# Semaphore accounting for the overflow rounds' result gathers, across the GpSimd, Scalar and Vector engines

A Trainium2 kernel in raw Bass, reviewed for correctness before it was run.

## The reference

~~~python
import math
import jax
import jax.numpy as jnp
from jax import lax
import numpy as np
D_MODEL = 1024
BATCH = 1
SEQ = 128
DEPTH = 2
DEC_BATCH = 1
DEC_SEQ = 256
PAST_LEN = 128
GRID_W = 64
EPS = 1e-6
NEG_INF = -1e30
N_HEADS = 8
N_KV_HEADS = 2
GQA_GROUP = N_HEADS // N_KV_HEADS
HEAD_DIM = 64
ATTN_WIDTH = N_HEADS * HEAD_DIM
KV_WIDTH = N_KV_HEADS * HEAD_DIM
WINDOW = 128
BLOCK = 128
ROPE_THETA = 10000.0
SSD_HEADS = 8
SSD_HEADDIM = 64
SSD_WIDTH = SSD_HEADS * SSD_HEADDIM
SSD_GROUPS = 2
D_STATE = 64
BC_WIDTH = SSD_GROUPS * D_STATE
D_CONV = 5
CHUNK = 128
XBC_WIDTH = SSD_WIDTH + 2 * BC_WIDTH
MIX_WIDTH = ATTN_WIDTH + SSD_WIDTH
IN_WIDTH = ATTN_WIDTH + 2 * KV_WIDTH + XBC_WIDTH + SSD_WIDTH + 2 * SSD_HEADS
N_EXPERTS = 16
N_EXPERT_GROUPS = 4
EXPERTS_PER_GROUP = N_EXPERTS // N_EXPERT_GROUPS
TOP_K = 2
D_FF = 256
kernel_name = 'hybrid_diffusion_ssd_swa_moe_step'
def rmsnorm(x, w):
    xf = x.astype(jnp.float32)
    y = xf * lax.rsqrt(jnp.mean(xf * xf, axis=-1, keepdims=True) + EPS)
    return (y * w.astype(jnp.float32)).astype(x.dtype)
def adaln(cvec, w_ada_l, b_ada_l):
    m = jax.nn.silu(cvec) @ w_ada_l + b_ada_l
    return jnp.split(m[:, None, :], 6, axis=-1)
def modulate(h, shift, scale):
    return h * (1 + scale) + shift
def axial_rope_tables(n_tokens, dtype):
    rows = n_tokens // GRID_W
    row = jnp.broadcast_to(jnp.arange(rows, dtype=jnp.float32)[:, None], (rows, GRID_W)).reshape(-1)
    col = jnp.broadcast_to(jnp.arange(GRID_W, dtype=jnp.float32)[None, :], (rows, GRID_W)).reshape(-1)
    n_freq = HEAD_DIM // 4
    inv_freq = jnp.power(ROPE_THETA, -jnp.arange(n_freq, dtype=jnp.float32) / n_freq)
    ang = jnp.concatenate([row[:, None] * inv_freq, col[:, None] * inv_freq], axis=-1)
    return jnp.cos(ang).astype(dtype), jnp.sin(ang).astype(dtype)
def apply_rope(x, cos, sin):
    half = HEAD_DIM // 2
    x1, x2 = x[..., :half], x[..., half:]
    c = cos[None, :, None, :]
    s = sin[None, :, None, :]
    return jnp.concatenate([x1 * c - x2 * s, x1 * s + x2 * c], axis=-1)
def depthwise_conv_centred(u, w, b):
    pad = (D_CONV - 1) // 2
    y = lax.conv_general_dilated(u, w[:, None, :].astype(u.dtype), window_strides=(1,),
                                 padding=[(pad, pad)], dimension_numbers=('NWC', 'WIO', 'NWC'),
                                 feature_group_count=u.shape[-1])
    return y + b.astype(u.dtype)
def project(h, w_in_l, conv_w_l, conv_b_l):
    b, l, _ = h.shape
    p = h @ w_in_l
    o1 = ATTN_WIDTH
    o2 = o1 + KV_WIDTH
    o3 = o2 + KV_WIDTH
    o4 = o3 + XBC_WIDTH
    o5 = o4 + SSD_WIDTH
    q = p[..., :o1].reshape(b, l, N_HEADS, HEAD_DIM)
    k = p[..., o1:o2].reshape(b, l, N_KV_HEADS, HEAD_DIM)
    v = p[..., o2:o3].reshape(b, l, N_KV_HEADS, HEAD_DIM)
    xbc = jax.nn.silu(depthwise_conv_centred(p[..., o3:o4], conv_w_l, conv_b_l))
    z = p[..., o4:o5]
    dt_raw = p[..., o5:].reshape(b, l, 2, SSD_HEADS)
    xs = xbc[..., :SSD_WIDTH].reshape(b, l, SSD_HEADS, SSD_HEADDIM)
    rep = SSD_HEADS // SSD_GROUPS
    bm = jnp.repeat(xbc[..., SSD_WIDTH:SSD_WIDTH + BC_WIDTH].reshape(b, l, SSD_GROUPS, D_STATE), rep, axis=2)
    cm = jnp.repeat(xbc[..., SSD_WIDTH + BC_WIDTH:].reshape(b, l, SSD_GROUPS, D_STATE), rep, axis=2)
    return q, k, v, xs, bm, cm, z, dt_raw
def segsum(a):
    t = a.shape[-1]
    cs = jnp.cumsum(a, axis=-1)
    seg = cs[..., :, None] - cs[..., None, :]
    mask = jnp.tril(jnp.ones((t, t), dtype=bool))
    return jnp.where(mask, seg, -jnp.inf)
def ssd_scan(xs, dt, a, bm, cm, init_state):
    b, l, h, p = xs.shape
    nc = l // CHUNK
    f32 = jnp.float32
    x = (xs.astype(f32) * dt[..., None]).reshape(b, nc, CHUNK, h, p)
    bc = bm.astype(f32).reshape(b, nc, CHUNK, h, D_STATE)
    cc = cm.astype(f32).reshape(b, nc, CHUNK, h, D_STATE)
    da = (dt * a).reshape(b, nc, CHUNK, h).transpose(0, 3, 1, 2)
    da_cs = jnp.cumsum(da, axis=-1)
    decay_in = jnp.exp(segsum(da))
    scores = jnp.einsum('bclhn,bcshn->bhcls', cc, bc) * decay_in
    y_diag = jnp.einsum('bhcls,bcshp->bclhp', scores, x)
    decay_to_end = jnp.exp(da_cs[..., -1:] - da_cs)
    chunk_states = jnp.einsum('bclhn,bhcl,bclhp->bchpn', bc, decay_to_end, x)
    chunk_states = jnp.concatenate([init_state[:, None], chunk_states], axis=1)
    chunk_decay = jnp.exp(segsum(jnp.pad(da_cs[..., -1], ((0, 0), (0, 0), (1, 0)))))
    states = jnp.einsum('bhzc,bchpn->bzhpn', chunk_decay, chunk_states)
    y_off = jnp.einsum('bclhn,bchpn,bhcl->bclhp', cc, states[:, :-1], jnp.exp(da_cs))
    y = (y_diag + y_off).reshape(b, l, h, p)
    return y, states[:, -1]
def gated_rmsnorm(y, z, w):
    shape = y.shape
    g = y.astype(jnp.float32) * jax.nn.silu(z.astype(jnp.float32))
    g = g.reshape(shape[:-1] + (SSD_GROUPS, SSD_WIDTH // SSD_GROUPS))
    g = g * lax.rsqrt(jnp.mean(g * g, axis=-1, keepdims=True) + EPS)
    return g.reshape(shape) * w.astype(jnp.float32)
def ssd_bidirectional(xs, bm, cm, z, dt_raw, dt_bias_l, a_log_l, d_l, norm_w_l, init_f, init_b):
    b, l = xs.shape[:2]
    dt = jax.nn.softplus(dt_raw.astype(jnp.float32) + dt_bias_l.astype(jnp.float32))
    a = -jnp.exp(a_log_l.astype(jnp.float32))
    y_f, s_f = ssd_scan(xs, dt[:, :, 0], a[0], bm, cm, init_f)
    flip = lambda t: jnp.flip(t, axis=1)
    y_b, s_b = ssd_scan(flip(xs), flip(dt[:, :, 1]), a[1], flip(bm), flip(cm), init_b)
    y = y_f + flip(y_b) + d_l.astype(jnp.float32)[:, None] * xs.astype(jnp.float32)
    out = gated_rmsnorm(y.reshape(b, l, SSD_WIDTH), z, norm_w_l).astype(xs.dtype)
    return out, s_f, s_b
def sink_probs(scores, sink):
    s = sink.astype(jnp.float32)[:, :, None]
    m = s
    for sc in scores:
        m = jnp.maximum(m, sc.max(axis=-1))
    probs = [jnp.exp(sc - m[..., None]) for sc in scores]
    denom = jnp.exp(s - m)
    for pr in probs:
        denom = denom + pr.sum(axis=-1)
    inv = 1.0 / denom
    return [pr * inv[..., None] for pr in probs]
def attn_context(q, k, v, sink):
    b, s = q.shape[:2]
    nq = s // BLOCK
    scale = HEAD_DIM ** -0.5
    sink = sink.reshape(N_KV_HEADS, GQA_GROUP)
    qb = q.reshape(b, nq, BLOCK, N_KV_HEADS, GQA_GROUP, HEAD_DIM).transpose(1, 0, 2, 3, 4, 5)
    def one_block(qblk):
        sc = jnp.einsum('bqkgd,bskd->bkgqs', qblk, k).astype(jnp.float32) * scale
        (pr,) = sink_probs([sc], sink)
        return jnp.einsum('bkgqs,bskd->bqkgd', pr, v.astype(jnp.float32))
    out = lax.map(one_block, qb)
    return out.transpose(1, 0, 2, 3, 4, 5).reshape(b, s, ATTN_WIDTH).astype(q.dtype)
def attn_latent(q, k, v, kc, vc, sink):
    b, l = q.shape[:2]
    nb = l // BLOCK
    scale = HEAD_DIM ** -0.5
    sink = sink.reshape(N_KV_HEADS, GQA_GROUP)
    qb = q.reshape(b, nb, BLOCK, N_KV_HEADS, GQA_GROUP, HEAD_DIM)
    pad = ((0, 0), (BLOCK, BLOCK), (0, 0), (0, 0))
    kp = jnp.pad(k, pad).reshape(b, nb + 2, BLOCK, N_KV_HEADS, HEAD_DIM)
    vp = jnp.pad(v, pad).reshape(b, nb + 2, BLOCK, N_KV_HEADS, HEAD_DIM)
    kband = jnp.concatenate([kp[:, :-2], kp[:, 1:-1], kp[:, 2:]], axis=2)
    vband = jnp.concatenate([vp[:, :-2], vp[:, 1:-1], vp[:, 2:]], axis=2)
    s_band = jnp.einsum('bnqkgd,bnskd->bnkgqs', qb, kband).astype(jnp.float32) * scale
    s_ctx = jnp.einsum('bnqkgd,bpkd->bnkgqp', qb, kc.astype(q.dtype)).astype(jnp.float32) * scale
    qpos = jnp.arange(BLOCK)[:, None]
    kpos = jnp.arange(3 * BLOCK)[None, :] - BLOCK
    within = jnp.abs(qpos - kpos) <= WINDOW
    key_abs = jnp.arange(nb)[:, None] * BLOCK + kpos
    valid = (key_abs >= 0) & (key_abs < l)
    mask = within[None, :, :] & valid[:, None, :]
    s_band = jnp.where(mask[None, :, None, None, :, :], s_band, NEG_INF)
    p_ctx, p_band = sink_probs([s_ctx, s_band], sink)
    out = (jnp.einsum('bnkgqp,bpkd->bnqkgd', p_ctx, vc.astype(jnp.float32))
           + jnp.einsum('bnkgqs,bnskd->bnqkgd', p_band, vband.astype(jnp.float32)))
    return out.reshape(b, l, ATTN_WIDTH).astype(q.dtype)
def mixer_context(h, w_in_l, conv_w_l, conv_b_l, sink_l, dt_bias_l, a_log_l, d_l, ssd_norm_l, w_out_l):
    q, k, v, xs, bm, cm, z, dt_raw = project(h, w_in_l, conv_w_l, conv_b_l)
    b = h.shape[0]
    attn = attn_context(q, k, v, sink_l)
    zero = jnp.zeros((b, SSD_HEADS, SSD_HEADDIM, D_STATE), jnp.float32)
    ssd, s_f, s_b = ssd_bidirectional(xs, bm, cm, z, dt_raw, dt_bias_l, a_log_l, d_l, ssd_norm_l, zero, zero)
    out = jnp.concatenate([attn, ssd], axis=-1) @ w_out_l
    state = jnp.stack([s_f, s_b], axis=1).astype(h.dtype)
    return out, k, v, state
def mixer_latent(h, kc, vc, st, rope_cos, rope_sin, w_in_l, conv_w_l, conv_b_l, sink_l,
                 dt_bias_l, a_log_l, d_l, ssd_norm_l, w_out_l):
    q, k, v, xs, bm, cm, z, dt_raw = project(h, w_in_l, conv_w_l, conv_b_l)
    q = apply_rope(q, rope_cos, rope_sin)
    k = apply_rope(k, rope_cos, rope_sin)
    attn = attn_latent(q, k, v, kc, vc, sink_l)
    init_f = st[:, 0].astype(jnp.float32)
    init_b = st[:, 1].astype(jnp.float32)
    ssd, _, _ = ssd_bidirectional(xs, bm, cm, z, dt_raw, dt_bias_l, a_log_l, d_l, ssd_norm_l, init_f, init_b)
    return jnp.concatenate([attn, ssd], axis=-1) @ w_out_l
def moe_ffn(h, w_router, router_bias, w_gate_l, w_up_l, w_down_l):
    b, l, d = h.shape
    t = h.reshape(b * l, d)
    scores = jax.nn.sigmoid((t @ w_router).astype(jnp.float32))
    sel = scores + router_bias.astype(jnp.float32)
    grp = sel.reshape(-1, N_EXPERT_GROUPS, EXPERTS_PER_GROUP)
    grp_score = lax.top_k(grp, TOP_K)[0].sum(axis=-1)
    best = jnp.argmax(grp_score, axis=-1)
    in_group = (jnp.arange(N_EXPERTS) // EXPERTS_PER_GROUP)[None, :] == best[:, None]
    masked = jnp.where(in_group, sel, NEG_INF)
    _, idx = lax.top_k(masked, TOP_K)
    w = jnp.take_along_axis(scores, idx, axis=-1)
    w = w / w.sum(axis=-1, keepdims=True)
    gates = jnp.sum(jax.nn.one_hot(idx, N_EXPERTS, dtype=jnp.float32) * w[..., None], axis=1)
    hid = jax.nn.silu(jnp.einsum('nd,edf->enf', t, w_gate_l)) * jnp.einsum('nd,edf->enf', t, w_up_l)
    hid = hid * gates.T[:, :, None].astype(hid.dtype)
    out = jnp.einsum('enf,efd->nd', hid, w_down_l)
    return out.reshape(b, l, d)
def setup_inputs(seed: int = 0) -> dict:
    key = jax.random.key(seed)
    ks = jax.random.split(key, 26)
    f32 = jnp.float32
    def nrm(k, shape, scale):
        return jax.random.normal(k, shape, f32) * scale
    x_prompt = nrm(ks[0], (BATCH, SEQ, D_MODEL), 1.0)
    x_sample = nrm(ks[1], (DEC_BATCH, DEC_SEQ, D_MODEL), 1.0)
    cache_k = nrm(ks[2], (DEC_BATCH, DEPTH, PAST_LEN, N_KV_HEADS, HEAD_DIM), 1.0)
    cache_v = nrm(ks[3], (DEC_BATCH, DEPTH, PAST_LEN, N_KV_HEADS, HEAD_DIM), 1.0)
    state_ssm = nrm(ks[4], (DEC_BATCH, DEPTH, 2, SSD_HEADS, SSD_HEADDIM, D_STATE), 0.1)
    c = nrm(ks[5], (DEC_BATCH, D_MODEL), 1.0)
    c_ctx = nrm(ks[6], (D_MODEL,), 1.0)
    norm1_w = 1.0 + nrm(ks[7], (DEPTH, D_MODEL), 0.02)
    norm2_w = 1.0 + nrm(ks[8], (DEPTH, D_MODEL), 0.02)
    final_norm_w = 1.0 + nrm(ks[9], (D_MODEL,), 0.02)
    w_ada = nrm(ks[10], (DEPTH, D_MODEL, 6 * D_MODEL), 0.5 * D_MODEL ** -0.5)
    b_ada = nrm(ks[11], (DEPTH, 6 * D_MODEL), 0.02)
    w_in = nrm(ks[12], (DEPTH, D_MODEL, IN_WIDTH), D_MODEL ** -0.5)
    conv_w = nrm(ks[13], (DEPTH, D_CONV, XBC_WIDTH), D_CONV ** -0.5)
    conv_b = nrm(ks[14], (DEPTH, XBC_WIDTH), 0.01)
    attn_sink = nrm(ks[15], (DEPTH, N_HEADS), 0.5)
    dt0 = jnp.exp(jax.random.uniform(ks[16], (DEPTH, 2, SSD_HEADS), f32, math.log(1e-3), math.log(1e-1)))
    dt_bias = dt0 + jnp.log(-jnp.expm1(-dt0))
    a_log = jnp.log(jax.random.uniform(ks[17], (DEPTH, 2, SSD_HEADS), f32, 1.0, 16.0))
    d_skip = 1.0 + nrm(ks[18], (DEPTH, SSD_HEADS), 0.1)
    ssd_norm_w = 1.0 + nrm(ks[19], (DEPTH, SSD_WIDTH), 0.02)
    w_out = nrm(ks[20], (DEPTH, MIX_WIDTH, D_MODEL), MIX_WIDTH ** -0.5)
    w_router = nrm(ks[21], (D_MODEL, N_EXPERTS), D_MODEL ** -0.5)
    router_bias = nrm(ks[22], (N_EXPERTS,), 0.01)
    w_gate = nrm(ks[23], (DEPTH, N_EXPERTS, D_MODEL, D_FF), D_MODEL ** -0.5)
    w_up = nrm(ks[24], (DEPTH, N_EXPERTS, D_MODEL, D_FF), D_MODEL ** -0.5)
    w_down = nrm(ks[25], (DEPTH, N_EXPERTS, D_FF, D_MODEL), D_FF ** -0.5)
    return {'x_prompt': x_prompt, 'x_sample': x_sample, 'cache_k': cache_k, 'cache_v': cache_v,
            'state_ssm': state_ssm, 'c': c, 'c_ctx': c_ctx, 'norm1_w': norm1_w, 'norm2_w': norm2_w,
            'final_norm_w': final_norm_w, 'w_ada': w_ada, 'b_ada': b_ada, 'w_in': w_in,
            'conv_w': conv_w, 'conv_b': conv_b, 'attn_sink': attn_sink, 'dt_bias': dt_bias,
            'a_log': a_log, 'd_skip': d_skip, 'ssd_norm_w': ssd_norm_w, 'w_out': w_out,
            'w_router': w_router, 'router_bias': router_bias, 'w_gate': w_gate, 'w_up': w_up,
            'w_down': w_down}
def reference(x_prompt, x_sample, cache_k, cache_v, state_ssm, c, c_ctx,
              norm1_w, norm2_w, final_norm_w, w_ada, b_ada, w_in, conv_w, conv_b,
              attn_sink, dt_bias, a_log, d_skip, ssd_norm_w, w_out,
              w_router, router_bias, w_gate, w_up, w_down):
    xp = x_prompt
    xs = x_sample
    rope_cos, rope_sin = axial_rope_tables(xs.shape[1], xs.dtype)
    ctx_vec = c_ctx[None, :]
    new_k, new_v, new_s = [], [], []
    for l in range(DEPTH):
        sh1, sc1, g1, sh2, sc2, g2 = adaln(ctx_vec, w_ada[l], b_ada[l])
        h = modulate(rmsnorm(xp, norm1_w[l]), sh1, sc1)
        mix, k_ctx, v_ctx, s_ctx = mixer_context(h, w_in[l], conv_w[l], conv_b[l], attn_sink[l],
                                                 dt_bias[l], a_log[l], d_skip[l], ssd_norm_w[l], w_out[l])
        xp = xp + g1 * mix
        h = modulate(rmsnorm(xp, norm2_w[l]), sh2, sc2)
        xp = xp + g2 * moe_ffn(h, w_router, router_bias, w_gate[l], w_up[l], w_down[l])
        new_k.append(k_ctx)
        new_v.append(v_ctx)
        new_s.append(s_ctx)
        sh1, sc1, g1, sh2, sc2, g2 = adaln(c, w_ada[l], b_ada[l])
        h = modulate(rmsnorm(xs, norm1_w[l]), sh1, sc1)
        mix = mixer_latent(h, cache_k[:, l], cache_v[:, l], state_ssm[:, l], rope_cos, rope_sin,
                           w_in[l], conv_w[l], conv_b[l], attn_sink[l], dt_bias[l], a_log[l],
                           d_skip[l], ssd_norm_w[l], w_out[l])
        xs = xs + g1 * mix
        h = modulate(rmsnorm(xs, norm2_w[l]), sh2, sc2)
        xs = xs + g2 * moe_ffn(h, w_router, router_bias, w_gate[l], w_up[l], w_down[l])
    y_prompt = rmsnorm(xp, final_norm_w)
    y_sample = rmsnorm(xs, final_norm_w)
    new_cache_k = jnp.stack(new_k, axis=1)
    new_cache_v = jnp.stack(new_v, axis=1)
    new_state_ssm = jnp.stack(new_s, axis=1)
    return (y_prompt, y_sample, new_cache_k, new_cache_v, new_state_ssm)
_drawn_inputs = setup_inputs
def setup_inputs(seed=0):
    import zlib
    import numpy as np
    out = dict(_drawn_inputs(seed))
    spreads = {}
    factors = {'final_norm_w': 23.017, 'attn_sink': 18.425, 'conv_b': 3.635, 'ssd_norm_w': 2.916}
    for name, (base, spread) in spreads.items():
        noise = np.random.default_rng([zlib.crc32(name.encode()), seed]).standard_normal(out[name].shape)
        drawn = base * np.exp(spread * noise) if base else spread * noise
        out[name] = jnp.asarray(drawn.astype(out[name].dtype))
    for name, factor in factors.items():
        out[name] = (out[name] * factor).astype(out[name].dtype)
    return out
~~~

## The kernel before

This version passed the check below.

Parts that the change does not touch are left out, as marked.

~~~python
import concourse.bass as bass
from concourse import mybir
from contextlib import ExitStack
import numpy as np
P = 128
DM = 1024
KT = DM // P
DEPTH = 2
NT = 3
H = 8
HD = 64
KVH = 2
FREQ = HD // 2
AW = H * HD
IN_W = 2064
XBC0, Z0, DT0 = 768, 1536, 2048
XM = 6
TAPS = 5
PADW = 392
CONVW = PADW - (TAPS - 1)
SEG = (0, 132)
E = 16
F = 256
CAP = 128
MORE = -(-NT * P // CAP) - 1
SMALL = 18
SLOTS = 6
UNIT = KT * 512
ADA_U, IN_U, OUT_U, MOE_U = 12, 4, 2, 24
LAYER_U = ADA_U + IN_U + OUT_U + MOE_U
EPS = 1e-6
NEG = -1e30
SCALE = HD ** -0.5
def hybrid_step(nc, x_prompt, x_sample, cache_k, cache_v, state_ssm, c, c_ctx, norm1_w, norm2_w,
# ... lines 35 to 38 left out
    ALU = mybir.AluOpType
    ACT = mybir.ActivationFunctionType
    AX = mybir.AxisListType
    ctx = ExitStack()
    with ctx:
        def sb(name, *shape):
            return ctx.enter_context(nc.sbuf_tensor(name, [P, *shape], fp32))
        def sem(name):
            return ctx.enter_context(nc.semaphore(name))
# ... lines 48 to 83 left out
        tok_id = ctx.enter_context(nc.sbuf_tensor("tok_id", [P, NT, 2], bf16))
        e_row = sb("e_row", E)
        idx = ctx.enter_context(nc.sbuf_tensor("idx", [P, E], u32))
        y_idx = ctx.enter_context(nc.sbuf_tensor("y_idx", [P, 2, NT], u32))
        rounds = ctx.enter_context(nc.sbuf_tensor("rounds", [P, DEPTH], i32))
# ... lines 89 to 133 left out
        h_rows = nc.dram_tensor("h_rows", [NT * P, DM], fp32)
        y_exp = nc.dram_tensor("y_exp", [E * CAP, DM], fp32)
        bank = [ctx.enter_context(nc.psum_tensor(f"bank{i}", [P, 512], fp32)) for i in range(8)]
# ... lines 137 to 180 left out
        RESULT_STEPS = 11
        s_rounds, o_pass, o_step, o_rows, o_add, o_c, o_pos, o_sel, o_c0 = (sem(n) for n in (
            "rounds_counted", "over_passed", "over_step", "over_rows", "over_added", "over_results", "over_positions", "over_column", "over_ids_copied"))
        o_oh, o_idm, o_idx, o_w, o_g, o_tx, o_xgc, o_gu, o_sil, o_hid, o_th, o_htc, o_dn, o_yc, o_yst = (
# ... lines 185 to 200 left out
        STATES = ((0, 0), (1, 0), (0, 1), (1, 2))
        YOFF_BANK = {(1, 0): 3, (1, 1): 4, (2, 0): 5, (2, 1): 0}
        STORES = 2 + 4
# ... lines 204 to 222 left out
        def _(sp):
# ... lines 224 to 238 left out
                    sp.dma_start(dst, src).then_inc(landed[s], 16)
            def columns(u, w):
                v = w.rearrange("(k p) n -> p k n", p=P)
                if u >= SLOTS:
                    sp.wait_ge(*used(u - SLOTS))
                load(u % SLOTS, [(slot(u)[:, 4 * i:4 * i + 4, :], v[:, 4 * i:4 * i + 4, :]) for i in range(2)])
            def expert_unit(l, e, j, s):
                if j < 2:
                    load(s, [(slot(s)[:, :, i * F:(i + 1) * F],
                              w[l, e + j].rearrange("(k p) f -> p k f", p=P))
                             for i, w in enumerate((w_gate, w_up))])
                else:
                    load(s, [(ring[:, s, i * 2 * DM:(i + 1) * 2 * DM].rearrange("p (f n) -> p f n", f=2),
                              w_down[l, e + i].rearrange("(f p) n -> p f n", p=P)) for i in range(2)])
            u = 0
            for l in range(DEPTH):
                for units, w in ((ADA_U, w_ada), (IN_U, w_in), (OUT_U, w_out)):
                    for j in range(units):
                        columns(u, w[l, :, j * 512:(j + 1) * 512])
                        u += 1
                for s in range(SLOTS):
                    sp.wait_ge(*used(u + s - SLOTS))
                    expert_unit(l, 2 * (s // 3), s % 3, s)
                with sp.Fori(1, E // 4) as i:
                    for s in range(SLOTS):
                        pair, k = divmod(s, 3)
                        if k < 2:
                            sp.wait_ge(s_gu, 4 * i + (E * l + 2 * pair + k + 1 - 4))
                        else:
                            sp.wait_ge(s_dn, 4 * i + (E * l + 2 * pair + 2 - 4))
                        expert_unit(l, 4 * i + 2 * pair, k, s)
                u += MOE_U
                sp.wait_ge(s_dn, E * (l + 1))
                def again(e, q):
                    sp.wait_ge(o_dn, q + 1)
                    for i, w in enumerate((w_gate, w_up)):
                        sp.dma_start(slot(0)[:, :, i * F:(i + 1) * F],
                                     w[l, e].rearrange("(k p) f -> p k f", p=P)).then_inc(o_w, 16)
                    sp.dma_start(ring[:, 2, 0:2 * DM].rearrange("p (f n) -> p f n", f=2),
                                 w_down[l, e].rearrange("(f p) n -> p f n", p=P)).then_inc(o_w, 16)
                def all_used(steps):
                    sp.wait_ge(o_dn, steps + 1)
                    sp.sem_inc(o_pass, 1)
                overflow(sp, l, again, end=all_used)
            for t in range(NT):
                sp.wait_ge(s_y_out, t + 1)
                dst = y_prompt[0] if t == 0 else y_sample[0, (t - 1) * P:t * P, :]
                sp.dma_start(dst, xn[:, t, :]).then_inc(s_yst, 16)
            sp.wait_ge(s_yst, 16 * NT)
            sp.wait_ge(s_out, 16 * STORES * DEPTH)
        @block.gpsimd
        def _(pool):
            n = [0]
            def step(ins):
                n[0] += 1
                ins.then_inc(s_pool, 1)
                pool.wait_ge(s_pool, n[0])
            pool.sem_inc(o_c, 16)
            pool.memset(ident[:, :], 0.0)
            pool.memset(tri[:, :, :], 1.0)
            pool.memset(amask[:, :, :], 0.0)
            pool.memset(epst[:, 0:NT], -0.5)
            step(pool.memset(one[:, :], 1.0))
            iota = work[:, 3, :].bitcast(i32)
            pool.iota(iota[:, 0:CAP], pattern=[[1, CAP]], base=0, channel_multiplier=0)
            pool.iota(iota[:, CAP:CAP + 3], pattern=[[0, 3]], base=0, channel_multiplier=1)
            pool.iota(iota[:, CAP + 3:CAP + 6], pattern=[[P, 3]], base=0, channel_multiplier=0)
            pool.iota(iota[:, CAP + 6:CAP + 6 + E], pattern=[[CAP, E]], base=0, channel_multiplier=0)
            pool.iota(iota[:, 160:160 + E], pattern=[[-1, E]], base=E, channel_multiplier=0).then_inc(s_iota, 1)
            pool.affine_select(out=ident[:, :], in_=ident[:, :], compare_op=ALU.not_equal, fill=1.0, base=0,
                               pattern=[[-1, P]], channel_multiplier=1)
            pool.affine_select(out=tri[:, 0, :], in_=tri[:, 0, :], compare_op=ALU.is_ge, fill=0.0, base=0,
                               pattern=[[1, P]], channel_multiplier=-1)
            pool.affine_select(out=tri[:, 1, :], in_=tri[:, 1, :], compare_op=ALU.is_ge, fill=0.0, base=0,
                               pattern=[[-1, P]], channel_multiplier=1)
            pool.affine_select(out=amask[:, 1, :], in_=amask[:, 1, :], compare_op=ALU.is_ge, fill=NEG, base=0,
                               pattern=[[1, P]], channel_multiplier=-1)
            pool.affine_select(out=amask[:, 4, :], in_=amask[:, 4, :], compare_op=ALU.is_ge, fill=NEG, base=0,
                               pattern=[[-1, P]], channel_multiplier=1).then_inc(s_const, 1)
            def norm_rstd(k):
                pool.wait_ge(s_ss, NT * (k + 1))
                step(pool.tensor_scalar(ss[:, k, :], ss[:, k, :], 1.0 / DM, EPS, ALU.mult, ALU.add))
                pool.tensor_tensor(rstd[:, k, :], ss[:, k, :], epst[:, 0:NT], ALU.pow).then_inc(s_rstd, 1)
            for l in range(DEPTH):
                if l:
                    pool.wait_ge(s_stc, l)
                for d in range(2):
                    for jj in range(2):
                        pool.dma_start(st_in[:, d, jj, :, :],
                                       state_ssm[0, l, d].rearrange("(g j hh) p n -> j (hh p) g n", g=2, j=2)[jj]
                                       ).then_inc(s_state, 16)
                norm_rstd(2 * l)
                if l:
                    pool.wait_ge(s_fin, NT * l)
                for b, w in ((0, 2), (130, 4), (390, 2)):
                    last = pool.memset(xpd[:, :, b:b + w], 0.0)
                last.then_inc(s_zero, 1)
                if l == 0:
                    pool.wait_ge(s_small, 16 * SMALL)
                for t in (1, 2):
                    pool.wait_ge(s_qc, NT * l + t + 1)
                    pool.wait_ge(s_kvc, NT * l + t + 1)
                    v = qkv[:, t, 0:640].rearrange("p (h d) -> p h d", d=HD)
                    o = rot[:, t - 1, :].rearrange("p (h d) -> p h d", d=HD)
                    x1, x2 = v[:, :, 0:FREQ], v[:, :, FREQ:HD]
                    co, si = (rep(rope[:, i, t - 1, :], 10) for i in range(2))
                    x2s, x2c = (work[:, 2 * (t - 1) + i, 0:320].rearrange("p (h d) -> p h d", d=FREQ)
                                for i in range(2))
                    pool.tensor_tensor(o[:, :, 0:FREQ], x1, co, ALU.mult)
                    pool.tensor_tensor(o[:, :, FREQ:HD], x1, si, ALU.mult)
                    pool.tensor_tensor(x2s, x2, si, ALU.mult)
                    step(pool.tensor_tensor(x2c, x2, co, ALU.mult))
                    pool.tensor_tensor(o[:, :, 0:FREQ], o[:, :, 0:FREQ], x2s, ALU.subtract)
                    pool.tensor_tensor(o[:, :, FREQ:HD], o[:, :, FREQ:HD], x2c, ALU.add).then_inc(s_rope, 1)
                pool.wait_ge(s_da, l + 1)
                for t in range(NT):
                    pool.wait_ge(s_xtc, 4 * l + t + 1)
                    for d in range(2):
                        last = pool.tensor_tensor(heads(xdt[:, d, t, :]), heads(xs_tok[:, t, :]),
                                                  bc(dt[:, d, t, :], HD), ALU.mult)
                last.then_inc(s_xdt, 1)
                pool.wait_ge(s_xdt, l + 1)
                pool.wait_ge(s_ecs, l + 1)
                for k, (d, t) in enumerate(STATES):
                    pool.tensor_tensor(heads(work[:, k, :]), heads(xdt[:, d, t, :]),
                                       bc(wend[:, d, t, :], HD), ALU.mult).then_inc(s_xw, 1)
                for t in range(NT):
                    pool.wait_ge(s_gss, NT * l + t + 1)
                    step(pool.tensor_scalar(gss[:, t, :], gss[:, t, :], 1.0 / 256, EPS, ALU.mult, ALU.add))
                    pool.tensor_tensor(grs[:, t, :], gss[:, t, :], epst[:, 0:2], ALU.pow).then_inc(s_grs, 1)
                for k in range(6):
                    pool.wait_ge(s_oc, 6 * l + k + 1)
                    hf, t = k // 3, k % 3
                    xx = x[:, t, hf * 512:(hf + 1) * 512]
                    pool.tensor_tensor(xx, xx, work[:, k % 4, :], ALU.add).then_inc(s_x1, 1)
                norm_rstd(2 * l + 1)
                pool.wait_ge(s_h, 16 * NT * (l + 1))
                for e in range(E):
                    pool.wait_ge(s_idx, 2 * l + (1 if e < 4 else 2))
                    if E * l + e >= 4:
                        pool.wait_ge(s_tx, E * l + e - 3)
                    pool.indirect_dma_start(
                        out=xg[e % 4], out_offset=None, in_=h_rows[:, :],
                        in_offset=bass.IndirectOffsetOnAxis(ap=idx[:, e:e + 1], axis=0)
                    ).then_inc(gathered[e % 4], 16)
                pool.wait_ge(s_tx, E * (l + 1))
                def gather_again(e, q):
                    pool.wait_ge(o_idx, q + 1)
                    pool.sem_inc(o_pass, 1)
                    pool.indirect_dma_start(
                        out=xg[0], out_offset=None, in_=h_rows[:, :],
                        in_offset=bass.IndirectOffsetOnAxis(ap=idx[:, 0:1], axis=0)).then_inc(o_g, 16)
                for b in range(2):
                    pool.wait_ge(y_stored[b], 16 * (E // 2) * (l + 1) + 16)
                pool.wait_ge(s_yidx, l + 1)
                def result(dst, i, t):
                    return pool.indirect_dma_start(
                        out=dst, out_offset=None, in_=y_exp[:, :],
                        in_offset=bass.IndirectOffsetOnAxis(ap=y_idx[:, i, t:t + 1], axis=0))
                for t in range(NT):
                    result(xg[t], 0, t).then_inc(combined[t], 16)
                    result(acc[:, t, :], 1, t).then_inc(combined[t], 16)
                def gather_results(k):
                    pool.wait_ge(o_yst, 16 * E * k + 16 * E)
                    pool.wait_ge(o_rows, k + 1)
                    for j in range(2 * NT):
                        if j:
                            pool.wait_ge(o_add, 2 * NT * k + j)
                        pool.sem_inc(o_pass, 1)
                        result(xg[0], j % 2, j // 2).then_inc(o_c, 16)
                overflow(pool, l, gather_again, stop=gather_results)
                for t in range(NT):
                    pool.wait_ge(s_fin, NT * l + t + 1)
                    pool.tensor_tensor(x[:, t, :], x[:, t, :], acc[:, t, :], ALU.add).then_inc(s_x2, 1)
            norm_rstd(2 * DEPTH)
        @block.scalar
        def _(act):
            dma = act.dma_start
            act.sem_inc(s_yc, 2)
            for b in range(2):
                act.sem_inc(y_stored[b], 16)
            rows = lambda w: w.rearrange("l (k p) -> (l k) p", p=P)
            for dst, src in (
                    (prm_rows[0:16, :], rows(norm1_w)),
                    (prm_rows[16:32, :], rows(norm2_w)),
                    (prm_rows[32:40, :], c_ctx.rearrange("(k p) -> k p", p=P)),
                    (prm_rows[40:48, :], rows(c)),
                    (prm_rows[48:108, :], conv_w.rearrange("l t (m p) -> (l t m) p", p=P)),
                    (prm_rows[108:120, :], rows(conv_b)),
                    (bada_rows[0:96, :], rows(b_ada))):
                dma(dst, src).then_inc(s_rows, 16)
            dma(x[:, 0, :], x_prompt[0]).then_inc(s_x, 16)
            dma(x[:, 1:3, :], x_sample[0].rearrange("(t p) d -> p t d", p=P)).then_inc(s_x, 16)
            small = [(wr[:, :, :], w_router.rearrange("(k p) n -> p k n", p=P)),
                     (rb[:, :], router_bias.partition_broadcast(P)),
                     (rope[:, 0, :, :], rope_cos.rearrange("(t p) f -> p t f", p=P)),
                     (rope[:, 1, :, :], rope_sin.rearrange("(t p) f -> p t f", p=P))]
            for l in range(DEPTH):
                small += [(wdt[:, l, :, :], w_in[l, :, DT0:IN_W].rearrange("(k p) n -> p k n", p=P)),
                          (vec[:, l, 0:16], dt_bias[l].rearrange("d h -> (d h)").partition_broadcast(P)),
                          (vec[:, l, 16:32], a_log[l].rearrange("d h -> (d h)").partition_broadcast(P)),
                          (vec[:, l, 32:40], d_skip[l].partition_broadcast(P)),
                          (vec[:, l, 40:48], attn_sink[l].partition_broadcast(P)),
                          (ckv[:, 0, l, :], cache_k[0, l].rearrange("s k d -> s (k d)")),
                          (ckv[:, 1, l, :], cache_v[0, l].rearrange("s k d -> s (k d)"))]
            assert len(small) == SMALL
            for dst, src in small:
                dma(dst, src).then_inc(s_small, 16)
            act.wait_ge(s_prmT, 1)
            act.activation(prm[:, 0:120], bank[0][:, 0:120], ACT.Copy).then_inc(s_prm, 1)
            act.wait_ge(s_prm, 1)
            act.activation(cT[:, :, :].rearrange("p k g -> p g k"),
                           prm[:, 32:48].rearrange("p (g k) -> p g k", g=2), ACT.Silu).then_inc(s_cT, 1)
            act.wait_ge(s_small, 16 * SMALL)
            act.activation(vec[:, :, 16:32], vec[:, :, 16:32], ACT.Exp).then_inc(s_a, 1)
            def ada(l):
                for k in range(ADA_U * l, ADA_U * (l + 1)):
                    act.wait_ge(s_ada, k + 1)
                    if k >= 2:
                        act.wait_ge(s_rowT, k - 1)
                    act.activation(ada_row[0:2, k % 2, :], bank[6 + k % 2][0:2, :], ACT.Copy).then_inc(s_row, 1)
            def sumsq(k):
                l = (k - 1) // 2
                if k == 0:
                    act.wait_ge(s_x, 32)
# ... lines 464 to 490 left out
            for l in range(DEPTH):
# ... lines 492 to 537 left out
                act.activation(init_st[:, :, :].rearrange("p d c -> p (d c)"), bank[4][:, :],
                               ACT.Copy).then_inc(s_stc, 1)
                act.wait_ge(s_cs, l + 1)
                act.activation(ecs[:, :, :, :], cs[:, :, :, :], ACT.Exp)
                act.activation(etot[:, :, :, :], tot[:, :, :, :], ACT.Exp)
                act.activation(wend[:, :, :, :], wend[:, :, :, :], ACT.Exp).then_inc(s_ecs, 1)
                act.wait_ge(s_sto, l + 1)
                act.activation(st_out, bank[2][:, :], ACT.Copy).then_inc(s_stoc, 1)
                act.wait_ge(s_stoc, l + 1)
                for d in range(2):
                    for jj in range(2):
                        dma(new_state[0, l, d].rearrange("(g j hh) p n -> j (hh p) g n", g=2, j=2)[jj],
                            st_out.rearrange("p (d j g n) -> p d j g n", d=2, j=2, g=2)[:, d, jj]
                            ).then_inc(s_out, 16)
                for k in range(12):
                    act.wait_ge(s_seg, 12 * l + k + 1)
                    act.activation(work[:, k % 2, :], work[:, k % 2, :], ACT.Exp).then_inc(s_dexp, 1)
                gate_copies(l, 0)
                for kt in range(0, KT, 2):
                    act.wait_ge(s_mt, KT * l + kt + 1)
                    act.activation(hT[:, kt, :], bank[kt][:, 0:3 * P], ACT.Copy).then_inc(s_mA, 1)
                sumsq(2 * l + 1)
                modulated(2 * l + 1)
                act.wait_ge(s_r, l + 1)
                act.activation(rt[:, 0, :, :].rearrange("p t e -> p (t e)"), bank[0][:, 0:NT * E], ACT.Exp,
                               scale=-1.0).then_inc(s_re, 1)
                for t in range(NT):
                    for hf in range(2):
                        act.wait_ge(s_bt, 6 * l + 2 * t + hf + 1)
                        act.activation(xn[:, t, hf * 512:(hf + 1) * 512], bank[1 + 2 * t + hf][:, :],
                                       ACT.Copy).then_inc(s_btc, 1)
                    act.wait_ge(s_btc, 6 * l + 2 * t + 2)
                    dma(h_rows[t * P:(t + 1) * P, :], xn[:, t, :]).then_inc(s_h, 16)
                gate_copies(l, 1)
                def silu(e, b):
                    act.wait_ge(s_gu, e + (E * l + 1))
                    act.activation(sil[:, b, :], bank[b][:, 0:F], ACT.Silu).then_inc(s_sil, 1)
                def store(e, b, turn):
                    act.wait_ge(s_dn, e + (E * l + 1))
                    act.wait_ge(y_stored[b], 16 * turn + (16 * (E // 2) * l + 16))
                    for hf in range(2):
                        act.activation(y_rows[:, b, hf * 512:(hf + 1) * 512], bank[5 + hf][:, :],
                                       ACT.Copy).then_inc(s_yc, 1)
                    act.wait_ge(s_yc, 2 * e + (2 * E * l + 4))
                    dma(y_exp[bass.ds(e * CAP, CAP), :], y_rows[:, b, :]).then_inc(y_stored[b], 16)
                silu(0, 0)
                with act.Fori(0, E // 2 - 1) as i:
                    silu(2 * i + 1, 1)
                    store(2 * i, 0, i)
                    silu(2 * i + 2, 0)
                    store(2 * i + 1, 1, i)
                silu(E - 1, 1)
                store(E - 2, 0, E // 2 - 1)
                store(E - 1, 1, E // 2 - 1)
                def results_read(k):
                    for t in range(NT):
                        act.wait_ge(combined[t], 32 * (l + 1))
                    act.wait_ge(o_c, 16 * 2 * NT * k + 16)
                    act.sem_inc(o_pass, 1)
                def again(e, q):
                    act.wait_ge(o_gu, q + 1)
                    act.activation(sil[:, 0, :], bank[0][:, 0:F], ACT.Silu).then_inc(o_sil, 1)
                    act.wait_ge(o_dn, q + 2)
                    for hf in range(2):
                        act.activation(y_rows[:, 0, hf * 512:(hf + 1) * 512], bank[5 + hf][:, :],
                                       ACT.Copy).then_inc(o_yc, 1)
                    act.wait_ge(o_yc, 2 * q + 2)
                    dma(y_exp[bass.ds(e * CAP, CAP), :], y_rows[:, 0, :]).then_inc(o_yst, 16)
                    act.wait_ge(o_yst, 16 * q + 16)
                overflow(act, l, again, start=results_read)
            act.wait_ge(s_fin, NT * DEPTH)
            dma(gateB[:, 0, :], final_norm_w.partition_broadcast(P)).then_inc(s_fnw, 16)
            sumsq(2 * DEPTH)
        @block.vector
        def _(dve):
            n = [0]
            def step(ins):
                n[0] += 1
                ins.then_inc(s_dve, 1)
                dve.wait_ge(s_dve, n[0])
            dve.wait_ge(s_iota, 1)
            iota = work[:, 3, :].bitcast(i32)
            dve.tensor_copy(slots_f[:, :], iota[:, 0:CAP])
            dve.tensor_copy(tok_id[:, :, 0], iota[:, CAP:CAP + 3])
            dve.tensor_copy(tok_id[:, :, 1], iota[:, CAP + 3:CAP + 6])
            dve.tensor_copy(e_row[:, :], iota[:, CAP + 6:CAP + 6 + E])
            dve.tensor_copy(tie[:, :], iota[:, 160:160 + E]).then_inc(s_iota, 1)
            dve.wait_ge(s_prmT, 2)
            dve.tensor_copy(bada[:, :], bank[1][:, 0:96]).then_inc(s_bada, 1)
            dve.wait_ge(s_bada, 1)
            dve.wait_ge(s_a, 1)
            step(dve.tensor_scalar(vec[:, :, 16:32], vec[:, :, 16:32], -1.0, None, ALU.mult))
            def ada(l):
                for j in range(ADA_U):
                    k = ADA_U * l + j
                    dve.wait_ge(s_rowT, k + 1)
                    dve.tensor_tensor(modT[:, l, 4 * j:4 * j + 4, :],
                                      bank[4 + k % 2][:, 0:8].rearrange("p (j g) -> p j g", g=2),
                                      bc(bada[:, 48 * l + 4 * j:48 * l + 4 * j + 4], 2), ALU.add
                                      ).then_inc(s_mod, 1)
                dve.wait_ge(s_mod, ADA_U * (l + 1))
                if l == 0:
                    dve.wait_ge(s_prm, 1)
                for w in range(2):
                    dve.scalar_tensor_tensor(
                        out=amod[:, 2 * l + w, :, :], in0=modT[:, l, 24 * w + 8:24 * w + 16, :], scalar=1.0,
                        in1=bc(prm[:, 16 * w + 8 * l:16 * w + 8 * l + 8], 2), op0=ALU.add, op1=ALU.mult
                    ).then_inc(s_amod, 1)
            def normed(k):
                dve.wait_ge(s_rstd, k + 1)
                for t in range(NT):
                    dve.tensor_scalar(xn[:, t, :], x[:, t, :], rstd[:, k, t:t + 1], None,
                                      ALU.mult).then_inc(s_xn, 1)
            def modulated(k):
                l, w = k // 2, k % 2
                dve.wait_ge(s_amod, k + 1)
                for kt in range(1, KT, 2):
                    dve.wait_ge(s_tr, KT * k + kt + 1)
                    for g, (a, b) in enumerate(((0, P), (P, 3 * P))):
                        last = dve.tensor_scalar(hT[:, kt, a:b], bank[kt][:, a:b], amod[:, k, kt, g:g + 1],
                                                 modT[:, l, 24 * w + kt, g:g + 1], ALU.mult, ALU.add)
                    last.then_inc(s_hD, 1)
            def gate_diags(l, w):
                for k in range(4):
                    i = 8 * l + 4 * w + k
                    if i:
                        dve.wait_ge(s_gb, i)
                    if w == 0 and k == 0:
                        dve.wait_ge(s_out, 16 * STORES * (l + 1))
                    col = 16 + 24 * w + 4 * (k % 2)
                    dve.tensor_tensor(diag[:, :, :], rep(ident[:, :], 4),
                                      bc(modT[:, l, col:col + 4, k // 2], P), ALU.mult).then_inc(s_dg, 1)
            for l in range(DEPTH):
                ada(l)
                normed(2 * l)
                modulated(2 * l)
                for t in range(NT):
                    dve.wait_ge(s_kv, NT * l + t + 1)
# ... lines 676 to 837 left out
                R = lambda i: rt[:, i, :, :].rearrange("p t e -> p (t e)")
# ... lines 839 to 911 left out
                result_rows(step)
                dve.sem_inc(s_yidx, 1)
                top = R(4)[:, 8:9]
                step(dve.tensor_reduce(top, bank[7][:, 48:64], AX.X, ALU.max))
# ... lines 916 to 924 left out
                        dve.tensor_copy(xgT[:, b, hf * 512:(hf + 1) * 512], bank[3 + hf][:, :]).then_inc(s_xgc, 1)
                def hidden(e, b):
                    dve.wait_ge(s_sil, e + (E * l + 1))
                    dve.tensor_tensor(hid[:, b, :], sil[:, b, :], bank[b][:, F:2 * F], ALU.mult).then_inc(s_hid, 1)
                def copy_hidden(e, b):
                    dve.wait_ge(s_th, e + (E * l + 1))
                    dve.tensor_copy(hidT[:, b, :], bank[2][:, 0:F]).then_inc(s_htc, 1)
                copy_rows(0, 0)
                copy_rows(1, 1)
                hidden(0, 0)
                with dve.Fori(0, E // 2 - 1) as i:
                    copy_hidden(2 * i, 0)
                    copy_rows(2 * i + 2, 0)
                    hidden(2 * i + 1, 1)
                    copy_hidden(2 * i + 1, 1)
                    copy_rows(2 * i + 3, 1)
                    hidden(2 * i + 2, 0)
                copy_hidden(E - 2, 0)
                hidden(E - 1, 1)
                copy_hidden(E - 1, 1)
                def next_round(k):
                    dve.tensor_scalar(R(1), R(1), float(CAP), None, ALU.subtract).then_inc(o_pos, 1)
                    dve.wait_ge(o_pos, k + 1)
                    dve.sem_inc(o_pass, 1)
                def again(e, q):
                    dve.tensor_copy(R(7)[:, 0:NT].unsqueeze(2), rt[:, 1, :, bass.ds(e, 1)]).then_inc(o_sel, 1)
                    dve.wait_ge(o_sel, q + 1)
                    dve.tensor_tensor(onehot[:, 0, :, :], rep(slots_f[:, :], NT), bc(R(7)[:, 0:NT], CAP),
                                      ALU.is_equal).then_inc(o_oh, 1)
                    dve.wait_ge(o_idm, q + 1)
                    dve.tensor_copy(R(4)[:, 16:17], bank[7][:, 64:65]).then_inc(o_c0, 1)
                    dve.wait_ge(o_c0, q + 1)
                    dve.tensor_tensor(idx[:, 0:1], R(4)[:, 16:17], bank[7][:, 65:66], ALU.add).then_inc(o_idx, 1)
                    dve.wait_ge(o_tx, q + 1)
                    dve.tensor_copy(xgT[:, 0, 0:512], bank[3][:, :])
                    dve.tensor_copy(xgT[:, 0, 512:1024], bank[4][:, :]).then_inc(o_xgc, 1)
                    dve.wait_ge(o_sil, q + 1)
                    dve.tensor_tensor(hid[:, 0, :], sil[:, 0, :], bank[0][:, F:2 * F], ALU.mult).then_inc(o_hid, 1)
                    dve.wait_ge(o_th, q + 1)
                    dve.tensor_copy(hidT[:, 0, :], bank[2][:, 0:F]).then_inc(o_htc, 1)
                for t in range(NT):
                    a = acc[:, t, :]
                    dve.wait_ge(combined[t], 32 * (l + 1))
                    step(dve.tensor_scalar(a, a, wt[:, 1, t:t + 1], None, ALU.mult))
                    step(dve.scalar_tensor_tensor(out=a, in0=xg[t], scalar=wt[:, 0, t:t + 1], in1=a,
                                                  op0=ALU.mult, op1=ALU.add))
                def add_results(k):
                    n = [0]
                    def round_step(ins):
                        n[0] += 1
                        ins.then_inc(o_step, 1)
                        dve.wait_ge(o_step, k * RESULT_STEPS + n[0])
                    result_rows(round_step)
                    assert n[0] == RESULT_STEPS
                    dve.sem_inc(o_rows, 1)
                    for j in range(2 * NT):
                        t, i = j // 2, j % 2
                        dve.wait_ge(o_c, 16 * 2 * NT * k + 16 * (j + 2))
                        dve.scalar_tensor_tensor(out=acc[:, t, :], in0=xg[0], scalar=wt[:, i, t:t + 1],
                                                 in1=acc[:, t, :], op0=ALU.mult, op1=ALU.add).then_inc(o_add, 1)
                        dve.wait_ge(o_add, 2 * NT * k + j + 1)
                    dve.sem_inc(o_pass, 1)
                overflow(dve, l, again, start=next_round, stop=add_results)
                dve.wait_ge(s_gbc, 8 * l + 8)
                for t in range(NT):
                    a = acc[:, t, :]
                    dve.tensor_tensor(a, a, gateB[:, grp(t), :], ALU.mult).then_inc(s_fin, 1)
            dve.wait_ge(s_rstd, 2 * DEPTH + 1)
            dve.wait_ge(s_fnw, 16)
            for t in range(NT):
                dve.scalar_tensor_tensor(out=xn[:, t, :], in0=x[:, t, :], scalar=rstd[:, 2 * DEPTH, t:t + 1],
                                         in1=gateB[:, 0, :], op0=ALU.mult, op1=ALU.mult).then_inc(s_y_out, 1)
        @block.tensor
        def _(pe):
            mm, tr = pe.matmul, pe.transpose
            pe.sem_inc(o_dn, 1)
            def arrived(u):
                pe.wait_ge(landed[u % SLOTS], 32 * (u // SLOTS + 1))
            pe.wait_ge(s_const, 1)
            pe.wait_ge(s_rows, 16 * 7)
            tr(bank[0][:, 0:120], prm_rows[0:120, :], ident[0:120, 0:120]).then_inc(s_prmT, 1)
            tr(bank[1][:, 0:96], bada_rows[0:96, :], ident[0:96, 0:96]).then_inc(s_prmT, 1)
            def ada(l, u0):
                def columns(k):
                    pe.wait_ge(s_row, k + 1)
                    if k >= 2:
                        pe.wait_ge(s_mod, k - 1)
                    for j in range(4):
                        last = tr(bank[4 + k % 2][:, 2 * j:2 * j + 2], ada_row[0:2, k % 2, j * P:(j + 1) * P],
                                  ident[0:2, 0:2])
                    last.then_inc(s_rowT, 1)
                for j in range(ADA_U):
                    k, u = ADA_U * l + j, u0 + j
                    arrived(u)
                    if k >= 2:
                        pe.wait_ge(s_row, k - 1)
                    for kt in range(KT):
                        last = mm(bank[6 + k % 2][0:2, :], cT[:, kt, :], slot(u)[:, kt, :],
                                  start=kt == 0, stop=kt == KT - 1)
                    last.then_inc(s_ada, 1)
                    if j:
                        columns(k - 1)
                columns(ADA_U * (l + 1) - 1)
            def norm_transposes(k):
                for t in range(NT):
                    pe.wait_ge(s_xn, NT * k + t + 1)
                for kt in range(KT):
                    for t in range(NT):
                        last = tr(bank[kt][:, t * P:(t + 1) * P], xn[:, t, kt * P:(kt + 1) * P], ident[:, :])
                    last.then_inc(s_tr, 1)
                pe.wait_ge(s_hA, 4 * (k + 1))
                pe.wait_ge(s_hD, 4 * (k + 1))
            def gate_rows(l, w):
                for k in range(4):
                    i = 8 * l + 4 * w + k
                    pe.wait_ge(s_dg, i + 1)
                    if k >= 2:
                        pe.wait_ge(s_gbc, i - 1)
# ... lines 1043 to 1047 left out
            for l in range(DEPTH):
# ... lines 1049 to 1294 left out
                GU, DN = (0, 1, 3, 4), (2, 2, 5, 5)
# ... lines 1296 to 1343 left out
                def banks_read(steps):
                    pe.wait_ge(o_yc, 2 * steps)
                    pe.sem_inc(o_pass, 1)
                overflow(pe, l, again, end=banks_read)
                pe.wait_ge(s_yc, 2 * E * (l + 1) + 2)
# ... lines 1349 to 1356 left out
_INS = ['x_prompt', 'x_sample', 'cache_k', 'cache_v', 'state_ssm', 'c', 'c_ctx', 'norm1_w', 'norm2_w',
        'final_norm_w', 'w_ada', 'b_ada', 'w_in', 'conv_w', 'conv_b', 'attn_sink', 'dt_bias', 'a_log',
        'd_skip', 'ssd_norm_w', 'w_out', 'w_router', 'router_bias', 'w_gate', 'w_up', 'w_down']
_OUTS = [(1, 128, 1024), (1, 256, 1024), (1, 2, 128, 2, 64), (1, 2, 128, 2, 64), (1, 2, 2, 8, 64, 64)]
def kernel(**inputs):
# ... lines 1362 to 1368 left out
    for name, a in [(n, inputs[n]) for n in _INS] + [("rope_cos", cos), ("rope_sin", sin)]:
        a = _np.ascontiguousarray(a)
        arrays[f"in_{name}_dram"] = a
        args.append(nc.dram_tensor(f"in_{name}_dram", a.shape, _mybir.dt.from_np(a.dtype), kind="ExternalInput").ap())
    for i, shape in enumerate(_OUTS):
        args.append(nc.dram_tensor(f"out_{i}_dram", shape, _mybir.dt.float32, kind="ExternalOutput").ap())
# ... lines 1375 to 1378 left out
~~~

## The change

When an expert receives more than `CAP` rows, extra rounds compute its rows beyond the first `CAP`, store them to `y_exp`, and gather results again into `xg[0]` to be added into `acc`. The change makes `o_c` count gather DMAs alone, starting from zero. The starting credit moves to `o_add`, which the Vector engine raises by one at entry and then once per add. GpSimd waits on `o_add` before every gather, and ScalarE waits on it before a new round may overwrite `y_exp`.

~~~diff
--- before.py
+++ after.py
@@ -292,9 +292,8 @@
             def step(ins):
                 n[0] += 1
                 ins.then_inc(s_pool, 1)
                 pool.wait_ge(s_pool, n[0])
-            pool.sem_inc(o_c, 16)
             pool.memset(ident[:, :], 0.0)
             pool.memset(tri[:, :, :], 1.0)
             pool.memset(amask[:, :, :], 0.0)
             pool.memset(epst[:, 0:NT], -0.5)
@@ -401,10 +400,9 @@
                 def gather_results(k):
                     pool.wait_ge(o_yst, 16 * E * k + 16 * E)
                     pool.wait_ge(o_rows, k + 1)
                     for j in range(2 * NT):
-                        if j:
-                            pool.wait_ge(o_add, 2 * NT * k + j)
+                        pool.wait_ge(o_add, 2 * NT * k + j + 1)
                         pool.sem_inc(o_pass, 1)
                         result(xg[0], j % 2, j // 2).then_inc(o_c, 16)
                 overflow(pool, l, gather_again, stop=gather_results)
                 for t in range(NT):
@@ -591,9 +589,9 @@
                 store(E - 1, 1, E // 2 - 1)
                 def results_read(k):
                     for t in range(NT):
                         act.wait_ge(combined[t], 32 * (l + 1))
-                    act.wait_ge(o_c, 16 * 2 * NT * k + 16)
+                    act.wait_ge(o_add, 2 * NT * k + 1)
                     act.sem_inc(o_pass, 1)
                 def again(e, q):
                     act.wait_ge(o_gu, q + 1)
                     act.activation(sil[:, 0, :], bank[0][:, 0:F], ACT.Silu).then_inc(o_sil, 1)
@@ -614,8 +612,9 @@
             def step(ins):
                 n[0] += 1
                 ins.then_inc(s_dve, 1)
                 dve.wait_ge(s_dve, n[0])
+            dve.sem_inc(o_add, 1)
             dve.wait_ge(s_iota, 1)
             iota = work[:, 3, :].bitcast(i32)
             dve.tensor_copy(slots_f[:, :], iota[:, 0:CAP])
             dve.tensor_copy(tok_id[:, :, 0], iota[:, CAP:CAP + 3])
@@ -978,12 +977,12 @@
                     assert n[0] == RESULT_STEPS
                     dve.sem_inc(o_rows, 1)
                     for j in range(2 * NT):
                         t, i = j // 2, j % 2
-                        dve.wait_ge(o_c, 16 * 2 * NT * k + 16 * (j + 2))
+                        dve.wait_ge(o_c, 16 * 2 * NT * k + 16 * (j + 1))
                         dve.scalar_tensor_tensor(out=acc[:, t, :], in0=xg[0], scalar=wt[:, i, t:t + 1],
                                                  in1=acc[:, t, :], op0=ALU.mult, op1=ALU.add).then_inc(o_add, 1)
-                        dve.wait_ge(o_add, 2 * NT * k + j + 1)
+                        dve.wait_ge(o_add, 2 * NT * k + j + 2)
                     dve.sem_inc(o_pass, 1)
                 overflow(dve, l, again, start=next_round, stop=add_results)
                 dve.wait_ge(s_gbc, 8 * l + 8)
                 for t in range(NT):
~~~

## The check

The check is the build for the chip, then a run in the instruction-level simulator with its race detector on. The run must end, and the outputs must be finite and agree with the reference within bounds. The ways it can end:

A. it passes
B. a data race: two accesses to the same memory (SBUF, PSUM or DRAM) that nothing orders, a PSUM bank conflict among them
C. a semaphore race: a wait that different increments can meet, or an increment or clear that is not ordered with a wait and can change what the wait sees
D. deadlock or hang: instructions wait on each other for ever, whether the build finds the cycle, the simulator stops, or the run times out
E. NaN or inf turns up in an output or on the way
F. wrong values: finite, but they differ from the reference by more than the check allows
G. a read of memory that was never written or still holds another tile's data, or an access out of bounds
H. the build refuses the kernel: no space, an operand or instruction that the hardware rules do not allow, or a check of the builder such as low-precision accumulation
I. the chip stops the program with an error

## The review, before the run

Notation: `2 * NT` is 6, k is the round number that `overflow` passes, and j runs from 0 to 5.

**`o_c` counts.** The only visible increment left is `result(xg[0], j % 2, j // 2).then_inc(o_c, 16)`. After gather j of round k the value is 96k + 16(j+1). VectorE waits for `16 * 2 * NT * k + 16 * (j + 1)`, which is the same number. At k=0, j=0 that is 16, reached only by the first gather. At k=1, j=0 it is 112, against 96 left by round 0. Gather j+1 is not issued until add j has completed, so two gathers never share the count in flight. The Trainium skill's DMA page asks for a dedicated semaphore that is zero at first DMA use; `o_c` now meets that.

**`o_add` counts.** `dve.sem_inc(o_add, 1)` gives 1, and add j of round k brings it to 6k + j + 2. VectorE's own wait is `2 * NT * k + j + 2`, which is exact. GpSimd waits for `2 * NT * k + j + 1` before gather j.
- k=0, j=0: needs 1, given by the initial credit.
- k=0, j=5: needs 6, the credit plus five adds.
- k=1, j=0: needs 7, the credit plus six adds.

So no gather overwrites `xg[0]` before the previous add has read it.

**`y_exp` reused across rounds.** This deserves the least trust, because ScalarE no longer waits on the DMA semaphore itself. `act.wait_ge(o_add, 2 * NT * k + 1)` at k=1 needs 7. That is the completion of add 5, which ran after VectorE saw `o_c` at 96, so all six gathers had finished reading `y_exp`. The chain DMA, `o_c`, VectorE, `o_add`, ScalarE, store is transitive and closed. At k=0 the first combine is still covered by `act.wait_ge(combined[t], 32 * (l + 1))`.

**Semaphore races on `o_add`.** All increments come from VectorE: one `sem_inc` at entry, then adds that are each followed by a wait.
- ScalarE's wait for 6k+1 precedes add 0 of round k, because that add needs a gather, which needs `o_yst` at `16 * E * k + 16 * E`, raised by ScalarE's later stores.
- GpSimd's wait for 6k+j+1 precedes add j, because add j needs the gather issued after that wait.

No later increment can run ahead of a pending wait. The mix of a starting `sem_inc` with instruction increments already exists in `pe.sem_inc(o_dn, 1)` and `act.sem_inc(s_yc, 2)`.

**Deadlock.** GpSimd's new j=0 wait is for adds of round k-1. VectorE finishes those before it raises `o_rows` to k+1, which GpSimd has already awaited, so the wait adds no new edge. ScalarE's wait at round k needs only round k-1 gathers and adds, whose `o_yst` inputs ScalarE has already produced.

**Second layer and zero rounds.** The old and new waits both use the same k, and both credits are given once outside the layer loop. If `overflow` carries k across layers, as the unreset semaphores require and the passing version implies, the equivalence holds. With no overflow rounds nothing shown waits on either semaphore; `o_add` simply remains at 1.

**`xg[0]` against the next round's `gather_again`.** This gather waits for `o_idx`, which VectorE raises only after `add_results` has waited for its last add. Unchanged and safe.

**Build.** `dve.sem_inc` is already used for `o_rows`. The register expressions have the same form as before. GpSimd's three waits before `pool.sem_inc(o_pass, 1)` resemble ScalarE's four before its own. One more wait value on GpSimd is small next to the set in VectorE's `add_results`.

**Numerics, shapes, bounds.** No operand, index, weight or add order changes.

The remaining doubt is a use of `o_c` or `o_add` in omitted lines that still assumes the old offset. Every visible wait on either was shifted consistently.

Chances: A 94%, B 1%, C 2%, D 1.5%, E 0.2%, F 0.5%, G 0.2%, H 0.5%, I 0.1%.

Forecast: A

## The result

The version passed the check.

## Which parts matter

Each of these was run through the same check:

- the change without its part at lines 405 to 406 (from `if j:`) of the kernel before: passed the check
- the change without its part at lines 595 to 595 (from `act.wait_ge(o_c, 16 * 2 * NT * k + 16)`) of the kernel before: passed the check
- the change without its part at lines 982 to 985 (from `dve.wait_ge(o_c, 16 * 2 * NT * k + 16 * (j + 2))`) of the kernel before: passed the check

## Why

The counts decide whether the change is right. The three partial runs decide how much the pass says about it.

**What the full change keeps in order.** In `add_results`, add j of round k waits for `o_c` at 96k + 16(j + 1). With the credit gone from `o_c`, exactly the gathers up to and including gather j give that number. GpSimd issues gather j only after `pool.wait_ge(o_add, 2 * NT * k + j + 1)`. With the credit of one from `dve.sem_inc(o_add, 1)`, that value means all 6k + j earlier adds are complete. So `xg[0]` has one gather or one add on it at a time, and two gathers never fill the same count.

**`y_exp` from one round to the next.** ScalarE stores into `y_exp` in a round after `act.wait_ge(o_add, 2 * NT * k + 1)`. For k = 1 that is 7, the credit plus six adds. Each add followed its gather's full count, so every read of `y_exp` in the round before had ended. For k = 0 the credit alone meets the wait, and `combined[t]` covers the first combine.

**What each small slip would do in a round that is entered** (by counting):

- The old GpSimd wait, `if j:` with `2 * NT * k + j`. For k = 0 and j = 1 it needs 1, which the credit already gives. Gather 1 could overwrite `xg[0]` while add 0 is reading it, and could help fill the 16 that add 0 waits for.
- The old ScalarE wait, 96k + 16 on `o_c`. For k = 0 it needs 16. `results_read` is passed to the omitted `overflow` as `start`, so ScalarE appears to wait there first and to make its `o_yst` stores later, in `again`. Gather 0 on GpSimd waits for those `o_yst` counts before it can raise `o_c`. Neither moves.
- The old VectorE waits. For k = 0 and j = 0 the wait on `o_c` needs 32. Gather 0 gives 16. Gather 1 waits for `o_add` at 2, which add 0 raises only after VectorE's wait. Neither moves.

**What the partial runs show.** All three of these mixed versions passed. Two of them would hang, and the third would leave an unordered overwrite, in the first extra round entered. The plain reading is that the check's inputs enter no extra round. This fits `CAP = 128` against an average of 48 rows per expert (384 tokens, two experts each, 16 experts) and `rounds`, a count that the kernel appears to compute at run time. The helper `overflow` is among the omitted lines, so this is inferred, not read.

**What the pass covers.** It covers the build with the new waits, and the ordinary path with the two starting increments changed. On that path no printed line outside the round callbacks waits on `o_c` or `o_add`, so nothing printed lets moving the credit disturb it.

**Not settled.** No run shown compares the old and new schemes in an extra round (not run). That k goes on counting into the second layer is also not shown; the waits need it, because nothing printed clears the semaphores. Correctness on the overflow path rests on the counting above alone.

## On a chip

The simulator pass leaves open how the gathers behave in extra rounds on a chip, for inputs that send more than `CAP` rows to one expert; this rests on the code and on the partial runs. The Trainium skill's page on DMA says that only the full increment of 16 means all data has landed, and that DMAs in flight together on one semaphore can satisfy a wait early; the full change's one-gather-at-a-time order respects this, but not run on a chip.

## The review in hindsight

The forecast was right. On the counts, the deciding step was the matching of "After gather j of round k the value is 96k + 16(j+1)" with VectorE's wait, together with the transitive chain through `o_add` for `y_exp`. The three mixed versions do not contradict those counts, though their passes do not confirm them either.

There is one real gap. The review wrote "With no overflow rounds nothing shown waits on either semaphore", and treated this as a side case. It was probably the only case the check reached. Setting `CAP = 128` against 768 assignments over 16 experts would have suggested it before any run. The review could then have separated two questions: whether the check passes, which needed mainly the build and the untouched ordinary path, and whether the new counts are right, which the check could not test.

It marked its assumption that k carries across layers as an assumption, and rightly so, since the helper is omitted. Its support for it, "the passing version implies", falls away if the earlier pass entered no extra round either.

## What to carry to other kernels

When a starting credit moves from one semaphore to another, every wait on both must shift together; write out the first and last trip of each round with numbers, since each of the three parts left behind here gives, by count, a hang or an early overwrite in an entered round. Then ask whether the check's inputs enter the changed path at all. Three half-applied versions of this change passed, two of which would hang by count in an entered round, so a pass alone does not show that a path guarded by a run-time count was run. An input that forces the path is needed before the counts can be called tested.
